# Reordering the gpsimd setup work in the mixing phase: pool-band construction, edge counts and the low parts of the convolution taps

A Trainium2 kernel in raw Bass, reviewed for correctness before it was run.

## The reference

~~~python
import jax, jax.numpy as jnp
from jax import lax
import numpy as np
D_MODEL = 1024
BATCH = 1
SEQ = 2048
DEPTH = 1
CHUNK = 64
MEM_LEN = 256
D_CONV = 3 * D_MODEL // 8
CONV_K = 31
D_POOL = 3 * D_MODEL // 8
POOL_WINDOWS = (2, 4, 8, 16)
N_POOL_GROUPS = len(POOL_WINDOWS)
POOL_GROUP = D_POOL // N_POOL_GROUPS
D_MEM = D_MODEL - D_CONV - D_POOL
N_MEM_HEADS = 4
MEM_HEAD_DIM = D_MEM // N_MEM_HEADS
D_MIX = D_CONV + D_POOL + D_MEM
D_IN = 2 * D_CONV + D_POOL + D_MEM
D_FF = 11 * D_MODEL // 4
FFN_K = 3
LN_EPS = 1e-5
DEEPNORM_ALPHA = (2.0 * DEPTH) ** 0.25
DEEPNORM_BETA = (8.0 * DEPTH) ** -0.25
kernel_name = "hybrid_conv_pool_memxattn_deepnorm_encoder"
def layer_norm(x, g, b):
    xf = x.astype(jnp.float32)
    mu = jnp.mean(xf, axis=-1, keepdims=True)
    var = jnp.mean(jnp.square(xf - mu), axis=-1, keepdims=True)
    return ((xf - mu) * lax.rsqrt(var + LN_EPS) * g.astype(jnp.float32) + b.astype(jnp.float32)).astype(x.dtype)
def causal_depthwise_conv(u, w, b):
    k, c = w.shape
    y = lax.conv_general_dilated(
        u, w[:, None, :].astype(u.dtype), window_strides=(1,), padding=[(k - 1, 0)],
        dimension_numbers=("NWC", "WIO", "NWC"), feature_group_count=c)
    return y + b.astype(u.dtype)
def pool_mixer(u, w_pool, scale):
    s = u.shape[1]
    uf = u.astype(jnp.float32)
    c = jnp.cumsum(uf, axis=1)
    maxw = max(POOL_WINDOWS)
    cp = jnp.pad(c, ((0, 0), (maxw, 0), (0, 0)))
    t1 = jnp.arange(1, s + 1, dtype=jnp.float32)[:, None]
    outs = []
    for g, w in enumerate(POOL_WINDOWS):
        lo, hi = g * POOL_GROUP, (g + 1) * POOL_GROUP
        win_sum = c[:, :, lo:hi] - cp[:, maxw - w:maxw - w + s, lo:hi]
        outs.append(win_sum / jnp.minimum(t1, float(w)) - uf[:, :, lo:hi])
    d = jnp.stack(outs, axis=2).astype(u.dtype)
    y = jnp.einsum("bsgc,gcd->bsgd", d, w_pool).reshape(u.shape)
    return y * scale
def memory_cross_attention(q, mem, w_mk, w_mv):
    b, s, _ = q.shape
    m = mem.shape[1]
    qh = q.reshape(b, s, N_MEM_HEADS, MEM_HEAD_DIM)
    kh = (mem @ w_mk).reshape(b, m, N_MEM_HEADS, MEM_HEAD_DIM)
    vh = (mem @ w_mv).reshape(b, m, N_MEM_HEADS, MEM_HEAD_DIM)
    scores = jnp.einsum("bshd,bmhd->bhsm", qh, kh).astype(jnp.float32) * (MEM_HEAD_DIM ** -0.5)
    probs = jax.nn.softmax(scores, axis=-1).astype(vh.dtype)
    o = jnp.einsum("bhsm,bmhd->bshd", probs, vh)
    return o.reshape(b, s, D_MEM)
def mixer(x, mem, w_in, conv_w, conv_b, conv_ln_g, conv_ln_b, pool_w, pool_scale, w_mk, w_mv, w_out):
    h = x @ w_in
    a_val = h[..., :D_CONV]
    a_gate = h[..., D_CONV:2 * D_CONV]
    p_in = h[..., 2 * D_CONV:2 * D_CONV + D_POOL]
    q = h[..., 2 * D_CONV + D_POOL:]
    a = a_val * jax.nn.sigmoid(a_gate)
    a = causal_depthwise_conv(a, conv_w, conv_b)
    a = jax.nn.silu(layer_norm(a, conv_ln_g, conv_ln_b))
    p = pool_mixer(p_in, pool_w, pool_scale)
    mo = memory_cross_attention(q, mem, w_mk, w_mv)
    return jnp.concatenate([a, p, mo], axis=-1) @ w_out
def conv_ffn(x, w_up, ffn_conv_w, ffn_conv_b, w_down):
    u = causal_depthwise_conv(x @ w_up, ffn_conv_w, ffn_conv_b)
    g = u[..., :D_FF]
    v = u[..., D_FF:]
    return (jax.nn.silu(g) * v) @ w_down
def setup_inputs(seed: int = 0) -> dict:
    key = jax.random.key(seed)
    ks = jax.random.split(key, 24)
    f32 = jnp.float32
    nrm = lambda k, shape, s: jax.random.normal(k, shape, f32) * s
    L = DEPTH
    return {
        "x": nrm(ks[0], (BATCH, SEQ, D_MODEL), 1.0),
        "mem": nrm(ks[1], (BATCH, MEM_LEN, D_MODEL), 1.0),
        "ln0_g": 1.0 + nrm(ks[2], (D_MODEL,), 0.02),
        "ln0_b": nrm(ks[3], (D_MODEL,), 0.02),
        "w_in": nrm(ks[4], (L, D_MODEL, D_IN), D_MODEL ** -0.5),
        "conv_w": nrm(ks[5], (L, CONV_K, D_CONV), CONV_K ** -0.5),
        "conv_b": nrm(ks[6], (L, D_CONV), 0.02),
        "conv_ln_g": 1.0 + nrm(ks[7], (L, D_CONV), 0.02),
        "conv_ln_b": nrm(ks[8], (L, D_CONV), 0.02),
        "pool_w": nrm(ks[9], (L, N_POOL_GROUPS, POOL_GROUP, POOL_GROUP), POOL_GROUP ** -0.5),
        "pool_scale": 1.0 + nrm(ks[10], (L, D_POOL), 0.1),
        "w_mk": nrm(ks[11], (L, D_MODEL, D_MEM), D_MODEL ** -0.5),
        "w_mv": nrm(ks[12], (L, D_MODEL, D_MEM), D_MODEL ** -0.5 * DEEPNORM_BETA),
        "w_out": nrm(ks[13], (L, D_MIX, D_MODEL), D_MIX ** -0.5 * DEEPNORM_BETA),
        "ln1_g": 1.0 + nrm(ks[14], (L, D_MODEL), 0.02),
        "ln1_b": nrm(ks[15], (L, D_MODEL), 0.02),
        "w_up": nrm(ks[16], (L, D_MODEL, 2 * D_FF), D_MODEL ** -0.5),
        "ffn_conv_w": nrm(ks[17], (L, FFN_K, 2 * D_FF), FFN_K ** -0.5),
        "ffn_conv_b": nrm(ks[18], (L, 2 * D_FF), 0.02),
        "w_down": nrm(ks[19], (L, D_FF, D_MODEL), D_FF ** -0.5 * DEEPNORM_BETA),
        "ln2_g": 1.0 + nrm(ks[20], (L, D_MODEL), 0.02),
        "ln2_b": nrm(ks[21], (L, D_MODEL), 0.02),
    }
def reference(x, mem, ln0_g, ln0_b, w_in, conv_w, conv_b, conv_ln_g, conv_ln_b, pool_w, pool_scale,
              w_mk, w_mv, w_out, ln1_g, ln1_b, w_up, ffn_conv_w, ffn_conv_b, w_down, ln2_g, ln2_b):
    x = layer_norm(x, ln0_g, ln0_b)
    for l in range(DEPTH):
        y = mixer(x, mem, w_in[l], conv_w[l], conv_b[l], conv_ln_g[l], conv_ln_b[l],
                  pool_w[l], pool_scale[l], w_mk[l], w_mv[l], w_out[l])
        x = layer_norm(DEEPNORM_ALPHA * x + y, ln1_g[l], ln1_b[l])
        y = conv_ffn(x, w_up[l], ffn_conv_w[l], ffn_conv_b[l], w_down[l])
        x = layer_norm(DEEPNORM_ALPHA * x + y, ln2_g[l], ln2_b[l])
    return x
_drawn_inputs = setup_inputs
def setup_inputs(seed=0):
    import zlib
    import numpy as np
    out = dict(_drawn_inputs(seed))
    spreads = {}
    factors = {'mem': 3.846,
     'ln0_g': 2.669,
     'ln0_b': 2.992,
     'conv_b': 7.414,
     'conv_ln_g': 40.429,
     'conv_ln_b': 44.094,
     'w_mk': 4.455,
     'w_mv': 3.731,
     'ln1_g': 2.757,
     'ln1_b': 2.748,
     'ffn_conv_b': 6.926,
     'ln2_g': 8.744,
     'ln2_b': 8.128}
    for name, (base, spread) in spreads.items():
        noise = np.random.default_rng([zlib.crc32(name.encode()), seed]).standard_normal(out[name].shape)
        drawn = base * np.exp(spread * noise) if base else spread * noise
        out[name] = __import__('jax').numpy.asarray(drawn.astype(out[name].dtype))
    for name, factor in factors.items():
        out[name] = (out[name] * factor).astype(out[name].dtype)
    return out
~~~

## The kernel before

This version passed the check below.

Parts that the change does not touch are left out, as marked.

~~~python
import concourse.bass as bass
from concourse import mybir
from collections import namedtuple
from contextlib import ExitStack
F32 = mybir.dt.float32
F32R = mybir.dt.float32r
ACT = mybir.ActivationFunctionType
ALU = mybir.AluOpType
AX = mybir.AxisListType
P = 128
D = 1024
SEQ = 2048
KT = D // P
D_CONV = D_POOL = 3 * D // 8
CONV_K = 31
POOL_WINDOWS = (2, 4, 8, 16)
POOL_GROUP = D_POOL // len(POOL_WINDOWS)
HEADS = 4
D_MEM = D - D_CONV - D_POOL
HEAD_DIM = D_MEM // HEADS
MEM = 256
D_IN = 2 * D_CONV + D_POOL + D_MEM
D_FF = 11 * D // 4
FFB = D_FF // P
CT = D_CONV // P
QT = D_MEM // P
JT = D_IN // P
ALPHA = 2.0 ** 0.25
EPS = 1e-5
SCALE = HEAD_DIM ** -0.5
def exact_parts(hi_w, lo_w, hi_x, lo_x):
    return ((hi_w, hi_x), (hi_w, lo_x), (lo_w, hi_x))
def build_identity(nc, pool, ident, sem):
    pool.memset(ident[:, :], 0.0).then_inc(sem, 1)
    pool.wait_ge(sem, 1)
    pool.affine_select(out=ident[:, :], in_=ident[:, :], compare_op=ALU.not_equal, fill=1.0, base=0,
                       pattern=[[-1, P]], channel_multiplier=1).then_inc(sem, 1)
def rstd_on_pool(pool, st, half, step):
    n = step[1]
# ... lines 40 to 45 left out
GROUP = 16
PHASES = 8
HALF = SEQ // 2
LAGS = 5
POOL_LAGS = (2, 2, 2, 3)
CONV_GROUPS = D_CONV // GROUP
POOL_GROUPS = D_POOL // GROUP
def project_phase(nc, a, x0_d, cp_d, mix_d, used):
    CH = 512
    NCH = SEQ // CH
    TT = CH // P
    RING = 6
    COLS = (512, 512, 384)
    with ExitStack() as ctx:
        sb = lambda n, s, d=F32: ctx.enter_context(nc.sbuf_tensor(n, s, d))
        def sem(n):
            used.append(ctx.enter_context(nc.semaphore(n)))
# ... lines 63 to 75 left out
        tp = ctx.enter_context(nc.psum_tensor("tp0", [P, 2, 512], F32))
        wb = ctx.enter_context(nc.psum_tensor("wb0", [P, 6, 512], F32))
# ... lines 78 to 110 left out
        def _(sp):
            def load_x(n):
                if n in (4, 5):
                    sp.wait_ge(win_lo, len(pieces))
                if n >= RING:
                    sp.wait_ge(x0_stored[n % RING], 16 * (n // RING))
                    sp.wait_ge(tp_ready, 2 * (n - RING) + 2)
                rows = a["x"][(n // 8) * HALF:(n // 8 + 1) * HALF, :].rearrange("(q r) d -> r q d", r=PHASES)[n % 8]
                sp.dma_start(x0[:, n % RING, :], rows).then_inc(x_loaded[n % RING], 16)
            def load_w(i):
                part, k0, k1, slot, dst = pieces[i]
# ... lines 122 to 130 left out
            def phases_of(c, row):
                r = 4 * (c % 2)
                return cp_d[row:row + P, :].rearrange("p (r h q) -> p r h q", r=PHASES, h=2)[:, r:r + 4, c // 2, :]
            def store_gated(c, t):
                sp.wait_ge(gated, c * CT + t + 1)
# ... lines 136 to 176 left out
            for i, s in enumerate(x0_stored):
                sp.wait_ge(s, 16 * len(range(i, SEQ // P, RING)))
        @block.gpsimd
        def _(pool):
# ... lines 181 to 224 left out
        def _(act):
# ... lines 226 to 235 left out
            def evacuate(c, n):
# ... lines 237 to 248 left out
                elif n < 3 * CT:
                    act.wait_ge(win_lo, len(pieces))
                    if c:
                        act.wait_ge(pin_stored, 16 * CT * c)
# ... lines 253 to 348 left out
def mixing_phase(nc, a, x0_d, cp_d, mix_d, x1_d, xop_d, used):
    CH = 256
    NCH = SEQ // CH
    TT = CH // P
    MT = MEM // P
    NG = CONV_GROUPS + POOL_GROUPS
    LEAD = max(LAGS, max(POOL_LAGS)) - 1
    QS = SEQ // PHASES
    with ExitStack() as ctx:
        sb = lambda n, s, d=F32: ctx.enter_context(nc.sbuf_tensor(n, s, d))
        sem = lambda n: ctx.enter_context(nc.semaphore(n))
# ... lines 360 to 382 left out
        late = sb("x1_operands_out", [P, 4 * D])
        cb = sb("conv_bias", [P, CONV_GROUPS])
        ratio = sb("pool_edge_ratio", [P, 8])
        counts = sb("pool_counts", [P, 8, PHASES])
        phase = sb("phase_of_row", [P, PHASES])
        edge = sb("pool_edge", [P, 2])
        ones = sb("channel_mean", [P, P])
# ... lines 390 to 393 left out
        ps_s = ctx.enter_context(nc.psum_tensor("scores_ps", [P, 2, 512], F32))
        ps_t = ctx.enter_context(nc.psum_tensor("probT_ps", [P, 2, 512], F32))
        ps_o = ctx.enter_context(nc.psum_tensor("attn_ps", [P, 512], F32))
        ps_m = ctx.enter_context(nc.psum_tensor("moment_ps", [P, 512], F32))
        ps_y = ctx.enter_context(nc.psum_tensor("y_ps", [P, 2, 512], F32))
# ... lines 399 to 489 left out
        gx_h, gx_l = (x[:, 0:3, :].rearrange("p k d -> p (k d)")[:, 1920:1920 + 4 * 264].rearrange("p (n s) -> p n s", n=4) for x in (wo_hi, wo_lo))
        band_h = wo_hi[:, 6:8, :].rearrange("p k d -> p (k d)")[:, 0:sum(POOL_LAGS) * P].rearrange("p (n j) -> p n j", j=P)
        band_raw = g_b[:, :, :].rearrange("p n d -> p (n d)")[:, 0:sum(POOL_LAGS) * P].rearrange("p (n j) -> p n j", j=P)
        same = g_b[:, :, :].rearrange("p n d -> p (n d)")[:, sum(POOL_LAGS) * P:(sum(POOL_LAGS) + 1) * P]
        g_bank = [ps_t[:, 0, 0:QS], ps_t[:, 1, 0:QS], ps_o[:, 0:QS], ps_m[:, 0:QS]]
        fold_pairs = {ci: [di for di in range(CT) if any(
            g * POOL_GROUP < (ci + 1) * P and (g + 1) * POOL_GROUP > ci * P and
            g * POOL_GROUP < (di + 1) * P and (g + 1) * POOL_GROUP > di * P for g in range(len(POOL_WINDOWS)))]
            for ci in range(CT)}
        pool_blocks = []
        for g in range(len(POOL_WINDOWS)):
            d0 = g * POOL_GROUP
            while d0 < (g + 1) * POOL_GROUP:
# ... lines 503 to 505 left out
        def load_chunk(sp, c, s):
            rows, cols = c // 4 * D, c % 4 * CH
            sp.dma_start(mc[:, s, :, :], mix_d[rows:rows + D, cols:cols + CH].rearrange("(k p) s -> p k s", p=P)).then_inc(mc_loaded[s], 16)
        def store_x1(sp, c, u):
            sp.wait_ge(x1_ready, c * TT + u + 1)
# ... lines 511 to 524 left out
        def _(sp):
# ... lines 526 to 532 left out
            def load_group(n):
                if n >= 4:
                    sp.wait_ge(gx_lo, n - 3)
                if n >= 4 + CONV_GROUPS:
                    sp.wait_ge(g_fix, n - 3 - CONV_GROUPS)
                src = cp_d[n * GROUP:(n + 1) * GROUP, :].rearrange("c (r q) -> (c r) q", r=PHASES)
                sp.dma_start(gx_raw[:, n % 4, :], src).then_inc(gx_in[n % 4], 16)
            def load_taps(n):
                if n >= CONV_GROUPS:
                    return
                if n >= 3:
                    sp.wait_ge(gt_lo, n - 2)
                sp.dma_start(gt_raw[:, n % 3, :], a["conv_bands"][n * P:(n + 1) * P, :]).then_inc(gt_in[n % 3], 16)
            def store_group(n):
                if n < CONV_GROUPS:
                    sp.wait_ge(g_out, n + 1)
                else:
                    sp.wait_ge(g_fix, n - CONV_GROUPS + 1)
                for h in range(2):
                    dst = mix_d[h * D + n * GROUP:h * D + (n + 1) * GROUP, :].rearrange("c (r q) -> (c r) q", r=PHASES)
                    sp.dma_start(dst, g_res[:, n % 4, h * P:(h + 1) * P]).then_inc(g_stored[n % 4], 16)
            def load_pool_weights():
                sp.wait_ge(prep_zero, 2)
                for t, p, n, d0, g in pool_blocks:
                    c0 = g * POOL_GROUP
                    sp.dma_start(r_pw[p:p + n, t, c0:c0 + POOL_GROUP], a["pool_wT"][g, d0:d0 + n, :]).then_inc(land[3], 16)
            sp.dma_start(cb[:, :], a["conv_b_rows"]).then_inc(bias_in, 16)
            for n in range(3):
                load_group(n)
                load_taps(n)
            load_group(3)
            for n in range(NG):
                if n + 4 < NG:
                    load_group(n + 4)
                load_taps(n + 3)
                if n == 3:
                    sp.dma_start(r_memT, a["memT"].rearrange("(k p) m -> p k m", p=P)).then_inc(land[0], 16)
                if n == 6:
                    sp.dma_start(r_wk, a["w_mk"].rearrange("(k p) m -> p k m", p=P)).then_inc(land[1], 16)
                if n == 9:
                    sp.dma_start(psc[:, :], a["pool_scale"]).then_inc(land[3], 16)
                    load_pool_weights()
                if n in (12, 15):
                    load_wo((n - 12) // 3)
                if n == 24:
                    load_wo(2)
                if n == 20:
                    sp.dma_start(r_wv, a["w_mv"].rearrange("(k p) m -> p k m", p=P)).then_inc(land[2], 16)
                if n == 32:
                    load_wo(3)
                if n:
                    store_group(n - 1)
            store_group(NG - 1)
            for s in g_stored:
                sp.wait_ge(s, 16 * 2 * NG // 4)
            sp.wait_ge(prep_lo, 2)
            load_chunk(sp, 0, 0)
            for n in range(4, KT - 1):
                load_wo(n)
            sp.wait_ge(bands_hi, len(POOL_WINDOWS))
            sp.dma_start(cln[:, 0, :], a["conv_ln_g"]).then_inc(consts, 16)
            sp.dma_start(cln[:, 1, :], a["conv_ln_b"]).then_inc(consts, 16)
            sp.dma_start(g_b[:, 0, :], a["ln1_g"].rearrange("(o n) -> o n", o=1).to_broadcast((P, D))).then_inc(consts, 16)
            sp.dma_start(g_b[:, 1, :], a["ln1_b"].rearrange("(o n) -> o n", o=1).to_broadcast((P, D))).then_inc(consts, 16)
            sp.wait_ge(prep_lo, 3)
            for u in range(TT):
                load_x0(sp, 0, u)
            load_chunk(sp, 1, 1)
            load_wo(KT - 1)
            def turn_over(c, s, first=False, last=False):
                if not first:
                    if not (isinstance(c, int) and c == 1):
                        store_x1(sp, c - 2, 1)
                    load_x0(sp, c, 0)
                    if not (isinstance(c, int) and c == 1):
                        store_operands(sp, c - 2)
                    store_x1(sp, c - 1, 0)
                if not last:
                    sp.wait_ge(p_l, c + 1)
                    load_chunk(sp, c + 2, s)
                if not first:
                    load_x0(sp, c, 1)
            turn_over(0, 0, first=True)
            turn_over(1, 1)
            for h in range(1, NCH // 2 - 1):
                turn_over(h * 2, 0)
                turn_over(h * 2 + 1, 1)
            turn_over(NCH - 2, 0, last=True)
            turn_over(NCH - 1, 1, last=True)
            store_x1(sp, NCH - 2, 1)
            store_operands(sp, NCH - 2)
            store_x1(sp, NCH - 1, 0)
            store_x1(sp, NCH - 1, 1)
            store_operands(sp, NCH - 1)
            for s in x1_stored:
                sp.wait_ge(s, 16 * NCH)
            sp.wait_ge(xop_stored, 16 * 7 * NCH)
        @block.gpsimd
        def _(pool):
            build_identity(nc, pool, ident, ident_ok)
            pool.memset(ones[:, :], 1.0 / D_CONV).then_inc(ident_ok, 1)
            pool.memset(half[:, 0:1], -0.5).then_inc(half_ok, 1)
            pool.memset(half[:, 1:2], EPS).then_inc(half_ok, 1)
            pool.wait_ge(half_ok, 2)
            def operand_sums(c):
                low_a, up_a, low_b, up_b = xt[:, 0, 0:4, :], xt[:, 0, 4:8, :], xt[:, 1, 0:4, :], xt[:, 1, 4:8, :]
                n = 4 * c
                pool.wait_ge(x1t_out, 4 * (c + 1))
                if not (isinstance(c, int) and c == 0):
                    pool.wait_ge(xop_stored, 16 * 7 * c)
                pool.tensor_tensor(xs[:, 0, :, :], up_b, low_b, ALU.subtract).then_inc(x1_sums, 1)
                pool.tensor_tensor(xs[:, 1, :, :], low_b, low_a, ALU.subtract).then_inc(x1_sums, 1)
                pool.wait_ge(x1_sums, n + 2)
                pool.tensor_tensor(xs[:, 2, :, :], up_b, xs[:, 1, :, :], ALU.subtract).then_inc(x1_sums, 1)
                pool.wait_ge(x1_sums, n + 3)
                pool.tensor_tensor(xs[:, 3, :, :], up_a, xs[:, 2, :, :], ALU.subtract).then_inc(x1_sums, 1)
            def rstds(c, before):
                step = [pchain, 0]
                if before is not None:
                    operand_sums(before)
                pool.wait_ge(ln_var, c * TT + 1)
                rstd_on_pool(pool, st[:, 0, :], half, step).then_inc(ln_stats, 1)
                pool.wait_ge(ln_var, c * TT + 2)
                rstd_on_pool(pool, st[:, 1, :], half, step).then_inc(ln_stats, 1)
                pool.sem_clear(pchain)
            made = [0]
            def link(ins):
                made[0] += 1
                ins.then_inc(bands, 1)
                pool.wait_ge(bands, made[0])
            def taps_lo(n):
                pool.wait_ge(gt_hi, n + 1)
                h, l = (x[:, n % 3, :, :].rearrange("p s j -> p (s j)") for x in (gt_h, gt_l))
                pool.tensor_tensor(l, gt_raw[:, n % 3, :], h.bitcast(F32), ALU.subtract).then_inc(gt_lo, 1)
            for n in range(3):
                taps_lo(n)
            rows = "p (c r) -> p c r"
            link(pool.memset(same, 1.0))
            same_cr = same.rearrange(rows, r=PHASES)
            link(pool.affine_select(out=same_cr, in_=same_cr, compare_op=ALU.is_ge, fill=0.0, base=0,
                                    pattern=[[-PHASES, GROUP], [0, PHASES]], channel_multiplier=1))
            link(pool.affine_select(out=same_cr, in_=same_cr, compare_op=ALU.is_ge, fill=0.0, base=PHASES - 1,
                                    pattern=[[PHASES, GROUP], [0, PHASES]], channel_multiplier=-1))
            n = 0
            for w, lags in zip(POOL_WINDOWS, POOL_LAGS):
                for s in range(lags):
                    band = band_raw[:, n, :].rearrange(rows, r=PHASES)
                    link(pool.affine_select(out=band, in_=same_cr, compare_op=ALU.is_ge, fill=0.0, base=PHASES * s,
                                            pattern=[[PHASES, GROUP], [1, PHASES]], channel_multiplier=-1))
                    link(pool.affine_select(out=band, in_=band, compare_op=ALU.is_ge, fill=0.0, base=w - 1 - PHASES * s,
                                            pattern=[[-PHASES, GROUP], [-1, PHASES]], channel_multiplier=1))
                    if s == 0:
                        link(pool.affine_select(out=band, in_=band, compare_op=ALU.not_equal, fill=1.0 - w, base=0,
                                                pattern=[[-PHASES, GROUP], [-1, PHASES]], channel_multiplier=1))
                    n += 1
            pool.memset(counts[:, :, :], 1.0).then_inc(counts_ok, 1)
            pool.wait_ge(counts_ok, 1)
            for i, w in enumerate(POOL_WINDOWS):
                for t in range(w - 1):
                    last = pool.memset(counts[:, 2 * i + t // PHASES, t % PHASES:t % PHASES + 1], w / (t + 1))
            last.then_inc(counts_ok, 1)
            for n in range(3, CONV_GROUPS):
                taps_lo(n)
            for s in used:
                pool.sem_clear(s)
            rstds(0, None)
            with pool.Fori(1, NCH) as c:
                rstds(c, c - 1)
            operand_sums(NCH - 1)
        @block.tensor
        def _(pe):
            def scores(c, u):
                if u == 0:
                    pe.wait_ge(q_l, c + 1)
                pe.wait_ge(s_exp, c * TT + u)
                cols = slice(u * P, (u + 1) * P)
                for t in range(QT):
                    kh = kt_hi[:, t, :, :].rearrange("p h m -> p (h m)")
                    kl = kt_lo[:, t, :, :].rearrange("p h m -> p (h m)")
                    for i, (w, x) in enumerate(exact_parts(q_hi[:, t, cols], q_lo[:, t, cols], kh, kl)):
                        last = pe.matmul(ps_s[:, t, :], w, x, start=(i == 0), stop=(i == 2))
                last.then_inc(s_ready, 1)
            def mean(c):
                pe.wait_ge(c_sum, c + 1)
                pe.matmul(ps_m[:, 0:CH], ones[:, :], csum[:, 0, :], start=True, stop=True).then_inc(c_mean, 1)
            def turn(c, u):
                pe.wait_ge(s_norm, c * TT + u + 1)
                if isinstance(c, int) and c == 0:
                    pe.wait_ge(kv_lo, 2 * QT + 2 * MT)
                for b in range(2):
                    if u > 0:
                        pe.wait_ge(t_lo, 2 * (c * TT + u) + b - 1)
                    elif not (isinstance(c, int) and c < 2):
                        pe.wait_ge(x1t_out, (c - 2) * 4 + b + 3)
                    for i in range(4):
                        n = 4 * b + i
                        last = pe.transpose(ps_t[:, b, i * P:(i + 1) * P], prob[:, u, n * P:(n + 1) * P], ident[:, :])
                    last.then_inc(t_ready, 1)
            def turn_x1(c, u):
                pe.wait_ge(x1_ready, c * TT + u + 1)
                for b in range(2):
                    if u == 1:
                        pe.wait_ge(x1t_out, c * 4 + b + 1)
                    for i in range(4):
                        k = 4 * b + i
                        last = pe.transpose(ps_t[:, b, i * P:(i + 1) * P], r1[:, u, k * P:(k + 1) * P], ident[:, :])
                    last.then_inc(x1t_psum, 1)
            def variance(c):
                pe.wait_ge(c_sum2, c + 1)
                pe.matmul(ps_m[:, CH:2 * CH], ones[:, :], csum[:, 1, :], start=True, stop=True).then_inc(c_var, 1)
            def attend(c):
                pe.wait_ge(t_lo, 2 * TT * (c + 1))
                if isinstance(c, int) and c == 0:
                    pe.wait_ge(kv_lo, 2 * QT + 2 * MT)
                for t in range(QT):
                    n = 0
                    for h in (2 * t, 2 * t + 1):
                        for m in range(MT):
                            b = h * MT + m
                            for w, x in exact_parts(v_hi[:, m, h, :], v_lo[:, m, h, :], pt_hi[:, b, :], pt_lo[:, b, :]):
                                last = pe.matmul(ps_o[:, t * CH:(t + 1) * CH], w, x, start=(n == 0), stop=(n == 6 * MT - 1), skip_group_check=True)
                                n += 1
                last.then_inc(o_ready, 1)
            def project(c, s, n):
                u, b = n // 2, n % 2
                if n == 0:
                    pe.wait_ge(o_lo, c + 1)
                    pe.wait_ge(c_lo, c + 1)
                    pe.wait_ge(p_l, c + 1)
                if not (isinstance(c, int) and 2 * TT * c + n < 2):
                    pe.wait_ge(y_used, 2 * TT * c + n - 1)
                tok, cols = slice(u * P, (u + 1) * P), slice(b * 512, (b + 1) * 512)
                for k in range(KT):
                    for i, (w, x) in enumerate(exact_parts(mx_hi[:, s, k, tok], mx_lo[:, s, k, tok], wo_hi[:, k, cols], wo_lo[:, k, cols])):
                        last = pe.matmul(ps_y[:, b, :], w, x, start=(k == 0 and i == 0), stop=(k == KT - 1 and i == 2))
                last.then_inc(y_ready, 1)
            def group(n):
                pe.wait_ge(gx_lo, n + 1)
                if n >= 4:
                    pe.wait_ge(g_out, n - 3)
                bank, slot = g_bank[n % 4], n % 4
                if n < CONV_GROUPS:
                    pe.wait_ge(gt_lo, n + 1)
                    for s in range(LAGS):
                        cols = slice(LEAD - s, LEAD - s + QS)
                        for i, (w, x) in enumerate(exact_parts(gt_h[:, n % 3, s, :], gt_l[:, n % 3, s, :], gx_h[:, slot, cols], gx_l[:, slot, cols])):
                            last = pe.matmul(bank, w, x, start=(s == 0 and i == 0), stop=(s == LAGS - 1 and i == 2))
                else:
                    win = (n - CONV_GROUPS) * GROUP // POOL_GROUP
                    if (n - CONV_GROUPS) * GROUP % POOL_GROUP == 0:
                        pe.wait_ge(bands_hi, win + 1)
                    lags, first = POOL_LAGS[win], sum(POOL_LAGS[:win])
                    for s in range(lags):
                        cols = slice(LEAD - s, LEAD - s + QS)
                        for i, x in enumerate((gx_h, gx_l)):
                            last = pe.matmul(bank, band_h[:, first + s, :], x[:, slot, cols], start=(s == 0 and i == 0), stop=(s == lags - 1 and i == 1))
                last.then_inc(g_mm, 1)
            def keys():
                pe.wait_ge(prep_lo, 2)
                for t in range(QT):
                    for k in range(KT):
                        cols = slice(t * P, (t + 1) * P)
                        for i, (w, x) in enumerate(exact_parts(wk_hi[:, k, cols], wk_lo[:, k, cols], memT_hi[:, k, :], memT_lo[:, k, :])):
                            last = pe.matmul(ps_s[:, t, 0:MEM], w, x, start=(k == 0 and i == 0), stop=(k == KT - 1 and i == 2))
                    last.then_inc(prep_mm, 1)
            for n in range(NG):
                group(n)
                if n == CONV_GROUPS:
                    keys()
            pe.wait_ge(ident_ok, 3)
            pe.wait_ge(g_out, NG)
            pe.wait_ge(prep_lo, 3)
            pe.wait_ge(wo_l, CT)
            fold_bank = [ps_y[:, 0, :], ps_y[:, 1, :], ps_o[:, :], ps_m[:, :], ps_s[:, 0, :], ps_s[:, 1, :]]
            for ci in range(CT):
                for b in range(2):
                    if 2 * ci + b == 4:
                        pe.wait_ge(kv_lo, 2 * QT)
                    n = 0
                    ds_ = fold_pairs[ci]
                    for di in ds_:
                        rows = (pw_hi[:, di, ci * P:(ci + 1) * P], pw_lo[:, di, ci * P:(ci + 1) * P])
                        cols = slice(b * 512, (b + 1) * 512)
                        for w, x in exact_parts(*rows, wo_hi[:, CT + di, cols], wo_lo[:, CT + di, cols]):
                            last = pe.matmul(fold_bank[2 * ci + b], w, x, start=(n == 0), stop=(n == 3 * len(ds_) - 1))
                            n += 1
                    last.then_inc(fold_mm, 1)
            pe.wait_ge(prep_lo, 4)
            for t in range(MT):
                for k in range(KT):
                    cols = slice(t * P, (t + 1) * P)
                    for i, (w, x) in enumerate(exact_parts(memT_hi[:, k, cols], memT_lo[:, k, cols], wv_hi[:, k, :], wv_lo[:, k, :])):
                        last = pe.matmul(ps_t[:, t, 0:D_MEM], w, x, start=(k == 0 and i == 0), stop=(k == KT - 1 and i == 2))
# ... lines 826 to 861 left out
        def _(act):
# ... lines 863 to 914 left out
            def taps_hi(n):
                if n >= CONV_GROUPS:
                    return
                act.wait_ge(gt_in[n % 3], 16 * (n // 3 + 1))
# ... lines 919 to 921 left out
            def group_out(n):
                act.wait_ge(g_mm, n + 1)
                if n >= 4:
                    act.wait_ge(g_stored[n % 4], 32 * (n // 4))
                if n < CONV_GROUPS:
                    ins = act.activation(g_res[:, n % 4, :], g_bank[n % 4], ACT.Identity, bias=cb[:, n:n + 1])
                else:
                    ins = act.activation(g_res[:, n % 4, :], g_bank[n % 4], ACT.Copy)
                ins.then_inc(g_out, 1)
            def bands_out():
                act.wait_ge(bands, 3 + 2 * sum(POOL_LAGS) + len(POOL_LAGS))
                first = 0
                for w, lags in zip(POOL_WINDOWS, POOL_LAGS):
                    act.activation(band_h[:, first:first + lags, :], band_raw[:, first:first + lags, :], ACT.Copy, scale=1.0 / w).then_inc(bands_hi, 1)
                    first += lags
            def keys_out():
                for t in range(QT):
# ... lines 939 to 1029 left out
        def _(dve):
            made = [0]
            def link(ins):
                made[0] += 1
                ins.then_inc(chain, 1)
# ... lines 1035 to 1038 left out
            def query_lo(c, s):
                dve.wait_ge(q_h, c + 1)
                dve.tensor_tensor(q_lo[:, :, :], mc[:, s, 2 * CT:KT, :], q_hi[:, :, :].bitcast(F32), ALU.subtract).then_inc(q_l, 1)
                link(dve.tensor_tensor(csum[:, 0, :], mc[:, s, 0, :], mc[:, s, 1, :], ALU.add))
                dve.tensor_tensor(csum[:, 0, :], csum[:, 0, :], mc[:, s, 2, :], ALU.add).then_inc(c_sum, 1)
            def pooled_lo(c, s):
                dve.wait_ge(p_h, c + 1)
                dve.tensor_tensor(mx_lo[:, s, CT:2 * CT, :], mc[:, s, CT:2 * CT, :], mx_hi[:, s, CT:2 * CT, :].bitcast(F32), ALU.subtract).then_inc(p_l, 1)
            def maxima(c, u):
                dve.wait_ge(s_ready, c * TT + u + 1)
                link(dve.tensor_reduce(sm[:, u, 0:HEADS], ps_s[:, :, :].rearrange("p t (h m) -> p (t h) m", m=MEM), AX.X, ALU.max))
                dve.tensor_scalar(sm[:, u, HEADS:2 * HEADS], sm[:, u, 0:HEADS], -SCALE, None, ALU.mult).then_inc(s_max, 1)
            def normalise(c, u):
                dve.wait_ge(s_exp, c * TT + u + 1)
                link(dve.reciprocal(sm[:, u, 3 * HEADS:4 * HEADS], sm[:, u, 2 * HEADS:3 * HEADS]))
                for h in range(HEADS):
                    v = prob[:, u, h * MEM:(h + 1) * MEM]
# ... lines 1056 to 1061 left out
            def square_sum(c):
                dve.wait_ge(c_sq, c + 1)
                link(dve.tensor_tensor(csum[:, 1, :], csq[:, 0, :], csq[:, 1, :], ALU.add))
                dve.tensor_tensor(csum[:, 1, :], csum[:, 1, :], csq[:, 2, :], ALU.add).then_inc(c_sum2, 1)
            def scale_conv(c, s):
                dve.wait_ge(c_std, c + 1)
                link(dve.reciprocal(crs[:, :], crs[:, :]))
                rstd = crs[:, :].rearrange("p (o s) -> p o s", o=1).to_broadcast((P, CT, CH))
                dve.tensor_tensor(mc[:, s, 0:CT, :], mc[:, s, 0:CT, :], rstd, ALU.mult).then_inc(c_scl, 1)
# ... lines 1071 to 1091 left out
            def statistics(c, u):
                dve.wait_ge(y_used, 2 * (c * TT + u) + 2)
                dve.bn_stats(st[:, u, 0:6], r1[:, u, 0:512])
                link(dve.bn_stats(st[:, u, 6:12], r1[:, u, 512:1024]))
                dve.bn_aggr(st[:, u, 12:14], st[:, u, 0:12]).then_inc(ln_var, 1)
            def affine(c, u):
                dve.wait_ge(ln_norm, c * TT + u + 1)
                link(dve.tensor_tensor(r1[:, u, :], r1[:, u, :], g_b[:, 0, :], ALU.mult))
                dve.tensor_tensor(r1[:, u, :], r1[:, u, :], g_b[:, 1, :], ALU.add).then_inc(x1_ready, 1)
            def prep_low(lo, raw, hi, n):
# ... lines 1102 to 1111 left out
            def pool_edge(n):
                i = (n - CONV_GROUPS) * GROUP // POOL_GROUP
                x, y = gx_raw[:, n % 4, 0:2], g_res[:, n % 4, 0:2]
                dve.wait_ge(g_out, n + 1)
                if n > CONV_GROUPS:
                    dve.wait_ge(g_fix, n - CONV_GROUPS)
                link(dve.tensor_tensor(edge[:, :], y, x, ALU.add))
                link(dve.tensor_tensor(edge[:, :], edge[:, :], ratio[:, 2 * i:2 * i + 2], ALU.mult))
                dve.tensor_tensor(y, edge[:, :], x, ALU.subtract).then_inc(g_fix, 1)
            def edge_ratios():
                dve.wait_ge(ident_ok, 2)
                link(dve.tensor_reduce(phase[:, :], ident[:, :].rearrange("p (c r) -> p r c", r=PHASES), AX.X, ALU.add))
                dve.wait_ge(counts_ok, 2)
                rows = phase[:, :].rearrange("p (o r) -> p o r", o=1).to_broadcast((P, 8, PHASES))
                link(dve.tensor_tensor(counts[:, :, :], counts[:, :, :], rows, ALU.mult))
                link(dve.tensor_reduce(ratio[:, :], counts[:, :, :], AX.X, ALU.add))
            dve.memset(eps[:, :], EPS).then_inc(prep_zero, 1)
            dve.memset(r_pw, 0.0).then_inc(prep_zero, 1)
# ... lines 1130 to 1133 left out
            for n in range(NG):
                if n >= CONV_GROUPS:
                    pool_edge(n)
                if n + 3 < NG:
# ... lines 1138 to 1145 left out
                if n == 14:
                    edge_ratios()
                    dve.wait_ge(land[3], 16 * (len(pool_blocks) + 1))
                    for t in range(CT):
                        last = dve.tensor_scalar(r_pw[:, t, :], r_pw[:, t, :], psc[:, t:t + 1], None, ALU.mult)
# ... lines 1151 to 1231 left out
PAIRS = (4, 4, 3, 4, 4)
LEN = (FFB, FFB, SEQ // 256, SEQ // 256, SEQ // 256)
LOOPS = (((1, 10),), ((1, 3), (3, 10)), ((1, 3),), ((1, 3),), ())
BASE = (0, FFB, 2 * FFB, 2 * FFB + SEQ // 256, 2 * FFB + SEQ // 128)
BLOCKS = BASE[-1] + LEN[-1]
FIRST_PAIR = (0, 0, 0, 3, 7)
UP_STAGES = 2
LAST = len(LEN) - 1
Blk = namedtuple("Blk", "st i r")
def ffn_phase(nc, a, xop_d, x1_d, h_d, wdt_d, part_d, out):
    HT = SEQ // 2
    EDGE = 2 * P
    with ExitStack() as ctx:
        sb = lambda n, s, d=F32: ctx.enter_context(nc.sbuf_tensor(n, s, d))
        sem = lambda n: ctx.enter_context(nc.semaphore(n))
# ... lines 1247 to 1260 left out
        ps = ctx.enter_context(nc.psum_tensor("prod_ps", [P, 6, 512], F32))
# ... lines 1262 to 1306 left out
        GATE, VALUE = 0, 1
# ... lines 1308 to 1355 left out
        def _(sp):
# ... lines 1357 to 1371 left out
            def load_moving(st, j):
# ... lines 1373 to 1379 left out
                else:
                    dst = stage[:, slot, 0:m * 512].rearrange("p (m c) -> p m c", c=512)
                    if j in (0, 3, 5):
                        e, c = {0: (0, 0), 3: (1, 0), 5: (1, 1)}[j]
                        rows = a["w_down"][2 * q * P:2 * (q + m) * P, c * 512:(c + 1) * 512]
                        src = rows.rearrange("(m e p) c -> e p m c", e=2, p=P)[e]
                    else:
                        first = ((1, 2, 4, 6).index(j) * (FFB // 2) + q) * P
# ... lines 1388 to 1392 left out
            def load_wdown(q, c):
                if not (isinstance(q, int) and q == 0 and c == 0):
                    sp.wait_ge(wt_out, q * 128 + 64 * c)
                for e in range(2):
                    rows = a["w_down"][bass.ds((q * 2 + e) * P, P), :].rearrange("p (x c) -> p x c", x=2)
                    sp.dma_start(wt[:, 2 * e:2 * e + 2, :], rows[:, :, c * 256:(c + 1) * 256]).then_inc(wt_in, 16)
            def store_wdown_sums(q, c):
                sp.wait_ge(wt_sum, q * 8 + 4 * c + 4)
# ... lines 1401 to 1405 left out
            def store_y(b):
                if b.st == LAST:
                    for e in range(2):
                        sp.wait_ge(y_tile, (num(b) - BASE[LAST]) * 2 + e + 1)
                        rows = out[b.i // 4 * HT:(b.i // 4 + 1) * HT, :].rearrange("(q r) d -> r q d", r=PHASES)
                        sp.dma_start(rows[2 * (b.i % 4) + e], yt[:, b.r, e, :]).then_inc(y_out, 16)
                    return
                sp.wait_ge(c11, num(b) + 1)
# ... lines 1414 to 1859 left out
def build(nc, a, out):
    x0_d = nc.dram_tensor("x0_scratch", (SEQ, D), F32).ap()
    cp_d = nc.dram_tensor("conv_pool_in_scratch", (D_CONV + D_POOL, SEQ), F32).ap()
    mix_d = nc.dram_tensor("mix_scratch", (2 * D, HALF), F32).ap()
    x1_d = nc.dram_tensor("x1_scratch", (SEQ, D), F32).ap()
    xop_d = nc.dram_tensor("x1_operands", (2 * 7 * 4 * P, 512), F32).ap()
    h_d = nc.dram_tensor("hidden_scratch", (D_FF, SEQ), F32).ap()
    wdt_d = nc.dram_tensor("wdown_sums_scratch", (4 * (FFB // 2) * P, 512), F32).ap()
    part_d = nc.dram_tensor("y_scratch", (SEQ, D), F32).ap()
# ... lines 1869 to 1872 left out
def kernel(**inputs):
# ... lines 1874 to 1879 left out
    def lag_bands(w):
        bands = np.zeros((CONV_GROUPS, GROUP, PHASES, LAGS, GROUP, PHASES), w.dtype)
        for s in range(LAGS):
            for r_in in range(PHASES):
                for r in range(PHASES):
                    lag = PHASES * s + r - r_in
                    if 0 <= lag < CONV_K:
                        for c in range(GROUP):
                            bands[:, c, r_in, s, c, r] = w[CONV_K - 1 - lag].reshape(CONV_GROUPS, GROUP)[:, c]
        return bands.reshape(CONV_GROUPS * P, LAGS * P)
    tiles = [v for t in range(CT) for v in (t, CT + t)] + list(range(2 * CT, JT))
    laid = {
# ... lines 1892 to 1895 left out
        "conv_bands": lag_bands(i["conv_w"][0]),
        "conv_b_rows": by_partition(np.repeat(i["conv_b"][0], PHASES), CONV_GROUPS),
        "conv_ln_g": by_partition(i["conv_ln_g"][0], CT),
        "conv_ln_b": by_partition(i["conv_ln_b"][0], CT),
# ... lines 1900 to 1911 left out
    for name, v in laid.items():
        v = np.ascontiguousarray(v)
        arrays[f"in_{name}"] = v
        a[name] = nc.dram_tensor(f"in_{name}", v.shape, mybir.dt.from_np(v.dtype), kind="ExternalInput").ap()
    out = nc.dram_tensor("out_x", (SEQ, D), F32, kind="ExternalOutput").ap()
# ... lines 1917 to 1920 left out
~~~

## The change

The gpsimd queue used to build all nine pooling bands and the edge-count table before it went back to the low parts of the convolution taps, so group 3 and later waited behind a long chain of `affine_select` calls. The change moves the band code into a helper, `build_band`, and builds one band after each tap remainder from group 3 onwards. The edge counts follow once the taps are done. The arithmetic is unchanged; the aim is to keep the tensor engine fed while the bands are prepared.

~~~diff
--- before.py
+++ after.py
@@ -672,28 +672,28 @@
             link(pool.affine_select(out=same_cr, in_=same_cr, compare_op=ALU.is_ge, fill=0.0, base=0,
                                     pattern=[[-PHASES, GROUP], [0, PHASES]], channel_multiplier=1))
             link(pool.affine_select(out=same_cr, in_=same_cr, compare_op=ALU.is_ge, fill=0.0, base=PHASES - 1,
                                     pattern=[[PHASES, GROUP], [0, PHASES]], channel_multiplier=-1))
-            n = 0
-            for w, lags in zip(POOL_WINDOWS, POOL_LAGS):
-                for s in range(lags):
-                    band = band_raw[:, n, :].rearrange(rows, r=PHASES)
-                    link(pool.affine_select(out=band, in_=same_cr, compare_op=ALU.is_ge, fill=0.0, base=PHASES * s,
-                                            pattern=[[PHASES, GROUP], [1, PHASES]], channel_multiplier=-1))
-                    link(pool.affine_select(out=band, in_=band, compare_op=ALU.is_ge, fill=0.0, base=w - 1 - PHASES * s,
+            def build_band(n, w, s):
+                band = band_raw[:, n, :].rearrange(rows, r=PHASES)
+                link(pool.affine_select(out=band, in_=same_cr, compare_op=ALU.is_ge, fill=0.0, base=PHASES * s,
+                                        pattern=[[PHASES, GROUP], [1, PHASES]], channel_multiplier=-1))
+                link(pool.affine_select(out=band, in_=band, compare_op=ALU.is_ge, fill=0.0, base=w - 1 - PHASES * s,
+                                        pattern=[[-PHASES, GROUP], [-1, PHASES]], channel_multiplier=1))
+                if s == 0:
+                    link(pool.affine_select(out=band, in_=band, compare_op=ALU.not_equal, fill=1.0 - w, base=0,
                                             pattern=[[-PHASES, GROUP], [-1, PHASES]], channel_multiplier=1))
-                    if s == 0:
-                        link(pool.affine_select(out=band, in_=band, compare_op=ALU.not_equal, fill=1.0 - w, base=0,
-                                                pattern=[[-PHASES, GROUP], [-1, PHASES]], channel_multiplier=1))
-                    n += 1
+            kinds = [(w, s) for w, lags in zip(POOL_WINDOWS, POOL_LAGS) for s in range(lags)]
+            for n in range(3, CONV_GROUPS):
+                taps_lo(n)
+                if n - 3 < len(kinds):
+                    build_band(n - 3, *kinds[n - 3])
             pool.memset(counts[:, :, :], 1.0).then_inc(counts_ok, 1)
             pool.wait_ge(counts_ok, 1)
             for i, w in enumerate(POOL_WINDOWS):
                 for t in range(w - 1):
                     last = pool.memset(counts[:, 2 * i + t // PHASES, t % PHASES:t % PHASES + 1], w / (t + 1))
             last.then_inc(counts_ok, 1)
-            for n in range(3, CONV_GROUPS):
-                taps_lo(n)
             for s in used:
                 pool.sem_clear(s)
             rstds(0, None)
             with pool.Fori(1, NCH) as c:
~~~

## The check

The check is the build for the chip, then a run in the instruction-level simulator with its race detector on. The run must end, and the outputs must be finite and agree with the reference within bounds. The ways it can end:

A. it passes
B. a data race: two accesses to the same memory (SBUF, PSUM or DRAM) that nothing orders, a PSUM bank conflict among them
C. a semaphore race: a wait that different increments can meet, or an increment or clear that is not ordered with a wait and can change what the wait sees
D. deadlock or hang: instructions wait on each other for ever, whether the build finds the cycle, the simulator stops, or the run times out
E. NaN or inf turns up in an output or on the way
F. wrong values: finite, but they differ from the reference by more than the check allows
G. a read of memory that was never written or still holds another tile's data, or an access out of bounds
H. the build refuses the kernel: no space, an operand or instruction that the hardware rules do not allow, or a check of the builder such as low-precision accumulation
I. the chip stops the program with an error

## The review, before the run

**Band contents.** `kinds` lists (w, s) in the same order as the old nested loops: 2+2+2+3 = 9 entries. The loop over n = 3..23 has 21 trips, so all nine are built, at n = 3..11. Index `n - 3` runs 0..8, as before. The three selects and their bases are unchanged, and `rows` and `same_cr` exist before the helper runs. Safe.

**`bands` counts.** There are 3 links for `same`, 18 for the two selects per band and 4 for the s == 0 select, 25 in all. `bands_out` waits for `3 + 2 * sum(POOL_LAGS) + len(POOL_LAGS)` = 25. `link` still waits after each increment, so the in-place selects stay ordered.

The 25th increment now comes only after `taps_lo(11)`. ACT must therefore not reach `bands_out` before the work that feeds `taps_lo(11)`. The call site is not shown, so this is a second place to doubt.

**Memory.** `band_raw` and `same` lie in `g_b`. SP loads `g_b` only after `sp.wait_ge(bands_hi, len(POOL_WINDOWS))`. `taps_lo` touches only the `gt_*` buffers, so interleaving adds no overlap. No new race or unwritten read appears. The clears of `used` still follow everything they followed before.

**`counts_ok`, the place that deserves the least trust.** The two increments now come after `taps_lo(23)`; before, they came ahead of `taps_lo(3)`. Their reader is DVE: `edge_ratios` runs at `if n == 14:` and does `dve.wait_ge(counts_ok, 2)`. The question is whether gpsimd can finish `taps_lo(23)` while DVE stands at trip 14.

- `taps_lo(n)` waits for `gt_hi` ≥ n + 1, from ACT's `taps_hi(n)`.
- `gt_h` and `gt_l` have three slots (`n % 3`), read by PE in `group(n)`. `taps_lo` has no wait of its own on PE before it overwrites `gt_l`. The passing version therefore needs `taps_hi(n)` to be held until group n-3 is done, `g_mm` ≥ n - 2. Those lines are omitted, but slot reuse requires it.
- `group(n)` starts with `pe.wait_ge(gx_lo, n + 1)`.
- The low part of the group input is a tensor subtraction. The gpsimd block is shown whole and has no `gx_lo` increment, so the producer must be DVE. Its loop is guarded by `if n + 3 < NG`, which fits a lookahead of three.

With real numbers, DVE at trip 14 has produced low parts for groups 0..17, so `gx_lo` = 18. PE can complete groups 0..17, giving `g_mm` = 18. ACT can then do up to `taps_hi(20)`, and gpsimd up to `taps_lo(20)`.

`taps_lo(21)` needs `gt_hi` ≥ 22, hence `g_mm` ≥ 19, hence group 18, hence `gx_lo` ≥ 19. That increment belongs to DVE trip 15. DVE cannot leave trip 14, because `counts_ok` reaches 2 only after `taps_lo(23)`.

The cycle is DVE (`counts_ok`) → gpsimd (`gt_hi`) → ACT (`g_mm`) → PE (`gx_lo`) → DVE. Avoiding it would need `gx_lo` ≥ 21 by trip 14, a lookahead of six, which the loop guard does not suggest.

SP does not break the cycle. `load_group` waits for `gx_lo` n-3 and `load_taps` for `gt_lo` n-2, and both stall behind the same engines.

In the old order `counts_ok` depended on no tap after `taps_lo(2)`, so there was no such edge.

**Numerics, shapes, build rules.** The instructions and operands are the same as before, so there is nothing new for the build to refuse. Values would match if the run finished.

Chances: A 3%, B 1%, C 1%, D 93%, E 0.5%, F 0.5%, G 0.5%, H 0.3%, I 0.2%.

Forecast: D.

## The result

The version deadlocked.

~~~text
DeadlockException: Deadlock detected!
simulate(): machine quiescent with 19 timeline(s) still parked — deadlock:
  core 0 I-2271: parked on SemWait { wait: SyncWait { sync_type: semaphore, id: 149, ant_name: Some("group_lo_done"), wait_mode: sem_ge_imm, wait_value: Some(19), wait_reg: None }, receive_overhead_ns: 0 }
  core 0 I-2726: parked on SemWait { wait: SyncWait { sync_type: semaphore, id: 150, ant_name: Some("taps_hi_done"), wait_mode: sem_ge_imm, wait_value: Some(22), wait_reg: None }, receive_overhead_ns: 35 }
  core 0 I-2728: parked on DeviceAcquire { device: Engine { engine: Pool, component: WAIT_STAGE }, role: OTHER, parts: DeviceParts { mask: 65535, mode: 0 } }
  core 0 I-2730: parked on DeviceAcquire { device: Engine { engine: Pool, component: WAIT_STAGE }, role: OTHER, parts: DeviceParts { mask: 65535, mode: 0 } }
  core 0 I-2731: parked on DeviceAcquire { device: Engine { engine: Pool, component: WAIT_STAGE }, role: OTHER, parts: DeviceParts { mask: 65535, mode: 0 } }
  core 0 I-2733: parked on DeviceAcquire { device: Engine { engine: Pool, component: WAIT_STAGE }, role: OTHER, parts: DeviceParts { mask: 65535, mode: 0 } }
  core 0 I-2734: parked on DeviceAcquire { device: Engine { engine: Pool, component: WAIT_STAGE }, role: OTHER, parts: DeviceParts { mask: 65535, mode: 0 } }
  core 0 I-2735: parked on DeviceAcquire { device: Engine { engine: Pool, component: WAIT_STAGE }, role: OTHER, parts: DeviceParts { mask: 65535, mode: 0 } }
  core 0 I-2736: parked on DeviceAcquire { device: Engine { engine: Pool, component: WAIT_STAGE }, role: OTHER, parts: DeviceParts { mask: 65535, mode: 0 } }
  core 0 I-2737: parked on DeviceAcquire { device: Engine { engine: Pool, component: WAIT_STAGE }, role: OTHER, parts: DeviceParts { mask: 65535, mode: 0 } }
  core 0 I-2741: parked on DeviceAcquire { device: Engine { engine: Pool, component: ISSUE_QUEUE }, role: OTHER, parts: DeviceParts { mask: 65535, mode: 0 } }
  core 0 I-3191: parked on SemWait { wait: SyncWait { sync_type: semaphore, id: 149, ant_name: Some("group_lo_done"), wait_mode: sem_ge_imm, wait_value: Some(19), wait_reg: None }, receive_overhead_ns: 12 }
  core 0 I-4624: parked on SemWait { wait: SyncWait { sync_type: semaphore, id: 152, ant_name: Some("group_mm_done"), wait_mode: sem_ge_imm, wait_value: Some(19), wait_reg: None }, receive_overhead_ns: 4 }
  core 0 I-5323: parked on SemWait { wait: SyncWait { sync_type: semaphore, id: 163, ant_name: Some("pool_counts_done"), wait_mode: sem_ge_imm, wait_value: Some(2), 
~~~

## The repair

A later version passed the same check. Against the failing version:

~~~diff
--- before.py
+++ after.py
@@ -658,18 +658,24 @@
             made = [0]
             def link(ins):
                 made[0] += 1
                 ins.then_inc(bands, 1)
                 pool.wait_ge(bands, made[0])
             def taps_lo(n):
                 pool.wait_ge(gt_hi, n + 1)
                 h, l = (x[:, n % 3, :, :].rearrange("p s j -> p (s j)") for x in (gt_h, gt_l))
                 pool.tensor_tensor(l, gt_raw[:, n % 3, :], h.bitcast(F32), ALU.subtract).then_inc(gt_lo, 1)
+            pool.memset(counts[:, :, :], 1.0).then_inc(counts_ok, 1)
+            pool.wait_ge(counts_ok, 1)
+            for i, w in enumerate(POOL_WINDOWS):
+                for t in range(w - 1):
+                    last = pool.memset(counts[:, 2 * i + t // PHASES, t % PHASES:t % PHASES + 1], w / (t + 1))
+            last.then_inc(counts_ok, 1)
             for n in range(3):
                 taps_lo(n)
             rows = "p (c r) -> p c r"
             link(pool.memset(same, 1.0))
             same_cr = same.rearrange(rows, r=PHASES)
             link(pool.affine_select(out=same_cr, in_=same_cr, compare_op=ALU.is_ge, fill=0.0, base=0,
                                     pattern=[[-PHASES, GROUP], [0, PHASES]], channel_multiplier=1))
             link(pool.affine_select(out=same_cr, in_=same_cr, compare_op=ALU.is_ge, fill=0.0, base=PHASES - 1,
                                     pattern=[[PHASES, GROUP], [0, PHASES]], channel_multiplier=-1))
@@ -681,24 +687,18 @@
                                         pattern=[[-PHASES, GROUP], [-1, PHASES]], channel_multiplier=1))
                 if s == 0:
                     link(pool.affine_select(out=band, in_=band, compare_op=ALU.not_equal, fill=1.0 - w, base=0,
                                             pattern=[[-PHASES, GROUP], [-1, PHASES]], channel_multiplier=1))
             kinds = [(w, s) for w, lags in zip(POOL_WINDOWS, POOL_LAGS) for s in range(lags)]
             for n in range(3, CONV_GROUPS):
                 taps_lo(n)
                 if n - 3 < len(kinds):
                     build_band(n - 3, *kinds[n - 3])
-            pool.memset(counts[:, :, :], 1.0).then_inc(counts_ok, 1)
-            pool.wait_ge(counts_ok, 1)
-            for i, w in enumerate(POOL_WINDOWS):
-                for t in range(w - 1):
-                    last = pool.memset(counts[:, 2 * i + t // PHASES, t % PHASES:t % PHASES + 1], w / (t + 1))
-            last.then_inc(counts_ok, 1)
             for s in used:
                 pool.sem_clear(s)
             rstds(0, None)
             with pool.Fori(1, NCH) as c:
                 rstds(c, c - 1)
             operand_sums(NCH - 1)
         @block.tensor
         def _(pe):
             def scores(c, u):
~~~

## Which parts matter

Each of these was run through the same check:

- only the part of the repair at lines 667 to 667 (from `for n in range(3):`) of the failing version: failed with a data race ("RaceCondition: Single-core race (core 0) / WRITE(pool_counts) without proper synchronization with prior op WRITE(pool_counts) which is Pool instruction #123, but this WRITE is only synchronized with Pool instructions through #119. / Prior Instruction I-2759 :  PL Memset out=[dt.float32@pool_counts_set:[[64, 128], [1, 64]]] mode=Const constant=1065353216  update:S[pool_counts_done]++1")
- only the part of the repair at lines 690 to 695 (from `pool.memset(counts[:, :, :], 1.0).then_inc(counts_ok, 1)`) of the failing version: deadlocked, as before

## Why

**The fault.** The change moved the tap loop, `for n in range(3, CONV_GROUPS):` with `taps_lo(n)`, ahead of the block that fills `counts`. The second increment of `counts_ok` (`last.then_inc(counts_ok, 1)`) now comes after `taps_lo(23)` in the gpsimd queue. DVE needs it in the middle of its group loop: `if n == 14:` calls `edge_ratios()`, which does `dve.wait_ge(counts_ok, 2)`.

**Code order on each engine.**

- DVE: the wait at trip 14 stands before the 19th increment of `gx_lo`. The producing lines are left out. PE was through its wait for 18 and parked for 19, so `gx_lo` stood at 18. That fits groups 0 to 17 at trip 14 with a lookahead of three.
- PE: `group(18)` begins with `pe.wait_ge(gx_lo, n + 1)`, that is 19. Its last matmul, which comes after, would raise `g_mm` to 19.
- ACT: it is parked on "group_mm_done" at 19, before the 22nd increment of `gt_hi`.
- gpsimd: `taps_lo(21)` does `pool.wait_ge(gt_hi, n + 1)`, that is 22. The `counts` block comes after it.

DVE therefore waits for gpsimd, gpsimd for ACT, ACT for PE, and PE for DVE. The message has each of these waits: "pool_counts_done" at 2, "taps_hi_done" at 22, "group_mm_done" at 19 and "group_lo_done" at 19.

"group_lo_done" at 19 appears twice. Judged by instruction number, I-2271 comes before the gpsimd instructions and fits SP's `sp.wait_ge(gx_lo, n - 3)` in `load_group(22)`. I-3191 comes after them and fits PE. The cycle through PE does not need SP, but SP closes a second one: `load_taps(21)` stands after `load_group(22)` in SP's queue, and `taps_hi(21)` waits for that load through `gt_in`. The entries parked on the Pool WAIT_STAGE are instructions queued behind `taps_lo(21)`.

The version before had the `counts` block ahead of `taps_lo(3)`, behind the identity and constant setup, the taps that need `gt_hi` up to 3 and the band chain. Nothing in that prefix depended on DVE passing trip 14.

**The repair.** It moves the `counts` block to the head of this work, before `for n in range(3):`. `counts_ok` then reaches 2 without any wait on `gt_hi`, so the edge from DVE to gpsimd to ACT is gone. This cures the cycle.

Both halves of the move are needed:

- Deleting the late block alone leaves no increment of `counts_ok`, and that run deadlocked as before.
- Adding the early block alone gave a data race on `pool_counts`. The early block has already brought `counts_ok` to 2, so the late `pool.wait_ge(counts_ok, 1)` passes at once and no longer orders the small memsets behind the late full memset.

The numbers fit that reading. In the failing run the full memset appears to be I-2731. The early copy adds 1 memset, 1 wait and 1+3+7+15 = 26 small memsets, 28 instructions, which gives the reported I-2759.

`build_band`, `kinds` and their interleaving with the taps are not at fault. The repaired version keeps them and passes.

**Not settled.** The evidence does not say which ACT line holds the wait for `g_mm` 19. It could be `group_out(18)` or the slot guard before `taps_hi(21)`; both agree with the message. By the counts, any place before `taps_lo(21)` would break the cycle, but only two such places were run: after the band chain and ahead of `taps_lo(3)`, in the version before, and ahead of `taps_lo(0)`, in the repair.

## On a chip

The kernel should hang on a chip too. The Trainium skill's architecture overview has each engine run its own instruction stream, synchronised with the others only through semaphores, and its page on debugging hangs lists an unsatisfiable set of semaphore waits as a cause. No run on a chip is shown.

## The review in hindsight

The review was right. The step that decided it was to ask how far gpsimd can get while DVE stands at trip 14, and to answer with counts: `gx_lo` = 18, so `g_mm` = 18, so the taps stop at `taps_lo(20)`, and "`taps_lo(21)` needs `gt_hi` ≥ 22, hence `g_mm` ≥ 19, hence group 18, hence `gx_lo` ≥ 19". The tool's values 22, 19, 19 and 2 are the same.

Two links were inferred from lines left out: that DVE produces `gx_lo` three groups ahead, and that ACT holds `taps_hi(n)` until `g_mm` ≥ n - 2. The review marked both as inferences and tested the first by noting that a lookahead of six would be needed to escape. It also said that SP would stall without breaking the cycle, which fits I-2271. It did not note that SP's printed order, `load_group(22)` before `load_taps(21)`, holds back `taps_hi(21)` even without the second inference.

Its second doubt, that ACT might reach `bands_out` too early, turned out harmless, since the repaired version keeps that order and passes.

## What to carry to other kernels

When work is reordered within one engine's queue, list each increment that moves later and the waits it now stands behind. Then put its consumer at its own wait and count, engine by engine, how far the producer can still advance; if a limited number of slots ties the producer back to the consumer, the move can close a cycle. When a block that signals with absolute semaphore values is moved, remove the old copy: in a second copy the waits can be met already and then order nothing, as the run with only the early block added showed.
